# A change to a kernel

A Trainium2 kernel in Tile. Each change is traced through the code before it is run; then its result is given, and at the end why.

## The reference

~~~python
import jax, jax.numpy as jnp
from jax import lax
import numpy as np
D_MODEL = 1024
BATCH = 1
SEQ = 512
DEPTH = 2
GRID_W = 64
NA_WIN_ROWS = 8
NA_WIN_COLS = 16
NA_HEADS = 16
NA_HEAD_DIM = D_MODEL // NA_HEADS
MLA_HEADS = 16
MLA_Q_RANK = 384
MLA_KV_RANK = 256
MLA_NOPE = 64
MLA_ROPE = 32
MLA_V = 64
ROPE_BASE = 10000.0
Q_BLOCK = 128
PLE_DIM = 256
EPS = 1e-6
N_MIXERS = 2
N_A = (DEPTH + 1) // 2
N_B = DEPTH // 2
kernel_name = "hybrid_natten_mla_encoder"
def rmsnorm(x, g):
    xf = x.astype(jnp.float32)
    y = xf * lax.rsqrt(jnp.mean(xf * xf, axis=-1, keepdims=True) + EPS)
    return (y * g.astype(jnp.float32)).astype(x.dtype)
def rope_tables(seq, dim):
    inv = 1.0 / (ROPE_BASE ** (jnp.arange(0, dim, 2, dtype=jnp.float32) / dim))
    ang = jnp.arange(seq, dtype=jnp.float32)[:, None] * inv[None, :]
    return jnp.cos(ang), jnp.sin(ang)
def apply_rope(x, cos, sin):
    x1, x2 = jnp.split(x, 2, axis=-1)
    c = cos[None, :, None, :].astype(x.dtype)
    s = sin[None, :, None, :].astype(x.dtype)
    return jnp.concatenate([x1 * c - x2 * s, x1 * s + x2 * c], axis=-1)
def neighbourhood_attention(q, k, v, rpb):
    B, S, H, dh = q.shape
    rows = S // GRID_W
    kr = min(NA_WIN_ROWS, rows)
    kc = NA_WIN_COLS
    qg = q.reshape(B, rows, GRID_W, H, dh)
    kg = k.reshape(B, rows, GRID_W, H, dh)
    vg = v.reshape(B, rows, GRID_W, H, dh)
    cols = jnp.arange(GRID_W)
    col_start = jnp.clip(cols - kc // 2, 0, GRID_W - kc)
    col_idx = col_start[:, None] + jnp.arange(kc)[None, :]
    col_off = col_idx - cols[:, None] + (NA_WIN_COLS - 1)
    scale = dh ** -0.5
    def row_block(r):
        rs = jnp.clip(r - kr // 2, 0, rows - kr)
        q_r = lax.dynamic_index_in_dim(qg, r, axis=1, keepdims=False)
        k_band = lax.dynamic_slice_in_dim(kg, rs, kr, axis=1)
        v_band = lax.dynamic_slice_in_dim(vg, rs, kr, axis=1)
        k_win = k_band[:, :, col_idx]
        v_win = v_band[:, :, col_idx]
        row_off = rs + jnp.arange(kr) - r + (NA_WIN_ROWS - 1)
        bias = rpb[:, row_off[:, None, None], col_off[None, :, :]]
        bias = bias.transpose(0, 2, 1, 3).astype(jnp.float32)
        s = jnp.einsum('bwhd,biwjhd->bhwij', q_r, k_win).astype(jnp.float32) * scale
        s = (s + bias[None]).reshape(B, H, GRID_W, kr * kc)
        pr = jax.nn.softmax(s, axis=-1).reshape(B, H, GRID_W, kr, kc).astype(v.dtype)
        return jnp.einsum('bhwij,biwjhd->bwhd', pr, v_win)
    o = lax.map(row_block, jnp.arange(rows))
    return o.transpose(1, 0, 2, 3, 4).reshape(B, S, H, dh)
def block_attention(q, k, v):
    B, S, H, dqk = q.shape
    nb = S // Q_BLOCK
    qb = q.reshape(B, nb, Q_BLOCK, H, dqk).transpose(1, 0, 2, 3, 4)
    scale = dqk ** -0.5
    def one(qblk):
        s = jnp.einsum('bqhd,bkhd->bhqk', qblk, k).astype(jnp.float32) * scale
        pr = jax.nn.softmax(s, axis=-1).astype(v.dtype)
        return jnp.einsum('bhqk,bkhd->bqhd', pr, v)
    o = lax.map(one, qb)
    return o.transpose(1, 0, 2, 3, 4).reshape(B, S, H, v.shape[-1])
def mixer_na(xn, w_in, rpb, w_out):
    B, S, _ = xn.shape
    hd = NA_HEADS * NA_HEAD_DIM
    q, k, v, z = jnp.split(xn @ w_in, 4, axis=-1)
    shp = (B, S, NA_HEADS, NA_HEAD_DIM)
    o = neighbourhood_attention(q.reshape(shp), k.reshape(shp), v.reshape(shp), rpb)
    return (o.reshape(B, S, hd) * jax.nn.silu(z)) @ w_out
def mixer_mla(xn, w_in, q_norm, w_qb, kv_norm, w_kvb, w_out):
    B, S, _ = xn.shape
    H = MLA_HEADS
    c_q, c_kv, k_rope, z = jnp.split(
        xn @ w_in, [MLA_Q_RANK, MLA_Q_RANK + MLA_KV_RANK, MLA_Q_RANK + MLA_KV_RANK + MLA_ROPE], axis=-1)
    cos, sin = rope_tables(S, MLA_ROPE)
    q = (rmsnorm(c_q, q_norm) @ w_qb).reshape(B, S, H, MLA_NOPE + MLA_ROPE)
    q_nope, q_pe = jnp.split(q, [MLA_NOPE], axis=-1)
    q_pe = apply_rope(q_pe, cos, sin)
    kv = (rmsnorm(c_kv, kv_norm) @ w_kvb).reshape(B, S, H, MLA_NOPE + MLA_V)
    k_nope, v = jnp.split(kv, [MLA_NOPE], axis=-1)
    k_pe = apply_rope(k_rope[:, :, None, :], cos, sin)
    k = jnp.concatenate([k_nope, jnp.broadcast_to(k_pe, (B, S, H, MLA_ROPE))], axis=-1)
    q = jnp.concatenate([q_nope, q_pe], axis=-1)
    o = block_attention(q, k, v)
    return (o.reshape(B, S, H * MLA_V) * jax.nn.silu(z)) @ w_out
def setup_inputs(seed: int = 0) -> dict:
    key = jax.random.key(seed)
    ks = jax.random.split(key, 20)
    f32 = jnp.float32
    def w(k, shape, fan_in):
        return jax.random.normal(k, shape, f32) * fan_in ** -0.5
    def gain(k, shape):
        return 1.0 + 0.05 * jax.random.normal(k, shape, f32)
    na_in = 4 * NA_HEADS * NA_HEAD_DIM
    mla_in = MLA_Q_RANK + MLA_KV_RANK + MLA_ROPE + MLA_HEADS * MLA_V
    return {
        "x": jax.random.normal(ks[0], (BATCH, SEQ, D_MODEL), f32),
        "p": jax.random.normal(ks[1], (DEPTH, BATCH, SEQ, PLE_DIM), f32),
        "norm_g": gain(ks[2], (DEPTH, D_MODEL)),
        "na_w_in": w(ks[3], (N_A, D_MODEL, na_in), D_MODEL),
        "na_rpb": 0.1 * jax.random.normal(ks[4], (N_A, NA_HEADS, 2 * NA_WIN_ROWS - 1, 2 * NA_WIN_COLS - 1), f32),
        "na_w_out": w(ks[5], (N_A, NA_HEADS * NA_HEAD_DIM, D_MODEL), NA_HEADS * NA_HEAD_DIM),
        "mla_w_in": w(ks[6], (N_B, D_MODEL, mla_in), D_MODEL),
        "mla_q_norm": gain(ks[7], (N_B, MLA_Q_RANK)),
        "mla_w_qb": w(ks[8], (N_B, MLA_Q_RANK, MLA_HEADS * (MLA_NOPE + MLA_ROPE)), MLA_Q_RANK),
        "mla_kv_norm": gain(ks[9], (N_B, MLA_KV_RANK)),
        "mla_w_kvb": w(ks[10], (N_B, MLA_KV_RANK, MLA_HEADS * (MLA_NOPE + MLA_V)), MLA_KV_RANK),
        "mla_w_out": w(ks[11], (N_B, MLA_HEADS * MLA_V, D_MODEL), MLA_HEADS * MLA_V),
        "ple_norm": gain(ks[12], (DEPTH, D_MODEL)),
        "ple_w_gate": w(ks[13], (DEPTH, D_MODEL, D_MODEL), D_MODEL),
        "ple_w_proj": w(ks[14], (DEPTH, PLE_DIM, D_MODEL), PLE_DIM),
        "final_norm": gain(ks[15], (D_MODEL,)),
    }
def reference(x, p, norm_g, na_w_in, na_rpb, na_w_out, mla_w_in, mla_q_norm, mla_w_qb,
              mla_kv_norm, mla_w_kvb, mla_w_out, ple_norm, ple_w_gate, ple_w_proj, final_norm):
    for i in range(DEPTH):
        xn = rmsnorm(x, norm_g[i])
        j = i // N_MIXERS
        if i % N_MIXERS == 0:
            y = mixer_na(xn, na_w_in[j], na_rpb[j], na_w_out[j])
        else:
            y = mixer_mla(xn, mla_w_in[j], mla_q_norm[j], mla_w_qb[j],
                          mla_kv_norm[j], mla_w_kvb[j], mla_w_out[j])
        h = x + y
        gate = jax.nn.sigmoid(rmsnorm(h, ple_norm[i]) @ ple_w_gate[i])
        x = h + gate * (p[i] @ ple_w_proj[i])
    return rmsnorm(x, final_norm)
_drawn_inputs = setup_inputs
def setup_inputs(seed=0):
    import zlib
    import numpy as np
    out = dict(_drawn_inputs(seed))
    spreads = {}
    factors = {'norm_g': 6.554, 'na_rpb': 8.0, 'mla_q_norm': 8.0, 'mla_kv_norm': 8.0, 'ple_norm': 99.981}
    for name, (base, spread) in spreads.items():
        noise = np.random.default_rng([zlib.crc32(name.encode()), seed]).standard_normal(out[name].shape)
        drawn = base * np.exp(spread * noise) if base else spread * noise
        out[name] = __import__('jax').numpy.asarray(drawn.astype(out[name].dtype))
    for name, factor in factors.items():
        out[name] = (out[name] * factor).astype(out[name].dtype)
    return out
~~~

## The kernel

This version passes the check below. Parts that the changes do not touch are left out, as marked.

~~~python
from contextlib import ExitStack
import concourse.bass as bass
import concourse.tile as tile
from concourse import mybir
F32 = mybir.dt.float32
F32R = mybir.dt.float32r
AF = mybir.ActivationFunctionType
ALU = mybir.AluOpType
AX = mybir.AxisListType
PSUM = bass.MemoryType.PSUM
P = 128
S = 512
D = 1024
NT = S // P
KD = D // P
H = 16
EPS = 1e-6
NEG = -3.0e38
QSC = 96.0 ** -0.5
def win(t, r0, r1, off, dims):
    b = t[r0:r1]
    return bass.AP(tensor=b.tensor, offset=b.offset + off, ap=[list(b.ap[0])] + [list(d) for d in dims])
class Trunk:
    def __init__(self, tc, ctx, a, dbg=None):
        self.tc, self.nc, self.a = tc, tc.nc, a
        self.dbg = dbg or {}
        nc = self.nc
        ec = ctx.enter_context
        self.const = ec(tc.tile_pool(name="const", bufs=1))
        self.big = ec(tc.tile_pool(name="big", bufs=8))
        self.zp = ec(tc.tile_pool(name="zp", bufs=8))
        self.wp = ec(tc.tile_pool(name="wp", bufs=4))
        self.ps = ec(tc.tile_pool(name="ps", bufs=2, space=PSUM))
        self.ident = self.const.tile([P, P], F32, name="ident")
        nc.sync.dma_start(self.ident, a["ident"])
# ... lines 36 to 42 stand in the diff
        t = self.ps.tile([P, S], F32, name="ps_" + tag, tag=tag)
# ... lines 44 to 52 stand in the diff
        hi = pool.tile([P, 1024], F32R, name="whi", tag="whi", bufs=self.wxn if extra else 3)
        lo = pool.tile([P, 1024], F32R, name="wlo", tag="wlo", bufs=self.wxn if extra else 3)
        nc.scalar.activation(hi[:, :n], raw[:, :n], AF.Copy)
        nc.gpsimd.tensor_tensor(out=lo[:, :n], in0=raw[:, :n], in1=hi[:, :n].bitcast(F32), op=ALU.subtract)
        return hi, lo
    def split(self, hi, lo, src, scale=1.0):
        nc = self.nc
        nc.scalar.activation(hi, src, AF.Copy, scale=scale)
        if scale == 1.0:
            nc.vector.tensor_tensor(out=lo, in0=src, in1=hi.bitcast(F32), op=ALU.subtract)
        else:
            nc.vector.scalar_tensor_tensor(lo, src, scale, hi.bitcast(F32), op0=ALU.mult, op1=ALU.subtract)
    def move(self, dst, src):
        self.nc.sync.dma_start(dst.bitcast(F32), src.bitcast(F32))
    def mms(self, out, terms):
        nc = self.nc
        n = len(terms)
        for i, (l, r) in enumerate(terms):
            last = nc.tensor.matmul(out, l, r, start=i == 0, stop=i == n - 1)
        return last
    def rms(self, dst, src, g, n):
        nc = self.nc
        ss = self.small.tile([P, 1], F32, name="ss", tag="ss")
        rs = self.small.tile([P, 1], F32, name="rs", tag="rs")
        nc.scalar.activation(dst, src, AF.Square, accum_out=ss)
        nc.vector.tensor_scalar(ss, ss, 1.0 / n, EPS, op0=ALU.mult, op1=ALU.add)
        nc.gpsimd.tensor_tensor(out=rs, in0=ss, in1=self.half, op=ALU.pow)
        nc.vector.scalar_tensor_tensor(dst, src, rs, g, op0=ALU.mult, op1=ALU.mult)
    def bcast(self, pool, ap, n, name, tag=None, bufs=None):
        t = pool.tile([P, n], F32, name=name, tag=tag or name, bufs=bufs or 1)
        self.nc.sync.dma_start(t, bass.AP(tensor=ap.tensor, offset=ap.offset, ap=[[0, P], [1, n]]))
        return t
    def transposes(self, blocks):
        t = self.psum("T")
        for i, b in enumerate(blocks):
            self.nc.tensor.transpose(t[:, i * P:(i + 1) * P], b, self.ident)
        return t
    def rows_to_cols(self, xn, dst):
        for g in range(2):
            t = self.transposes([xn[:, (4 * g + i) * P:(4 * g + i + 1) * P] for i in range(4)])
            hi, lo = dst(g)
            self.split(hi, lo, t.rearrange("p (a b) -> p a b", a=4))
    def proj_T(self, out, w, xT):
        whi, wlo = w
        xh, xl = xT
        t = []
        W = lambda a, k: a[:, k * P:(k + 1) * P]
        X = lambda a, k: a[k // 4][:, k % 4, :]
        t += [(W(whi, k), X(xh, k)) for k in range(KD)]
        t += [(W(whi, k), X(xl, k)) for k in range(KD)]
        t += [(W(wlo, k), X(xh, k)) for k in range(KD)]
        return self.mms(out, t)
    def z_phase(self, wap, xT):
        zs = []
        for j in range(8):
            w = self.load_w(wap[j], 1024)
            ps = self.psum("mm")
            self.proj_T(ps, w, xT)
            z = self.zp.tile([P, S], F32, name="z", tag="z")
            self.nc.scalar.activation(z, ps, AF.Silu)
            zs.append(z)
        return zs
    def finish_pair(self, pool, OA, OB, z, oT, j):
# ... lines 116 to 118 left out
        nc.scalar.activation(tmp[0:64], OA[64:128], AF.Copy)
        nc.vector.tensor_tensor(out=u[0:64], in0=OA[0:64], in1=tmp[0:64], op=ALU.add)
        nc.scalar.activation(tmp[64:128], OB[0:64], AF.Copy)
        nc.vector.tensor_tensor(out=u[64:128], in0=OB[64:128], in1=tmp[64:128], op=ALU.add)
        nc.gpsimd.tensor_tensor(out=u, in0=u, in1=z, op=ALU.mult)
        hi = oT[0][j // 4][:, j % 4, :]
        lo = oT[1][j // 4][:, j % 4, :]
        nc.scalar.activation(hi, u, AF.Copy)
        nc.gpsimd.tensor_tensor(out=lo, in0=u, in1=hi.bitcast(F32), op=ALU.subtract)
# ... lines 128 to 132 left out
    def na_heads(self, pool, xT, zs, oT):
# ... lines 134 to 137 left out
        def project(j):
            if j % 2 == 0:
                g = j // 2
                wv = [self.load_w(a["na_v"][g, c], 1024) for c in range(2)]
                vts = V[g] = []
                for kt in range(4):
                    ps = self.psum("mm")
                    W = lambda s, k: wv[k // 4][s][:, (k % 4) * 256:(k % 4 + 1) * 256]
                    t = [(X(xh, k, kt), W(0, k)) for k in range(KD)]
                    t += [(X(xl, k, kt), W(0, k)) for k in range(KD)]
                    t += [(X(xh, k, kt), W(1, k)) for k in range(KD)]
                    self.mms(ps[:, :256], t)
                    vt = pool.tile([P, S], F32R, name="vt", tag="vt", bufs=8)
                    self.v_split(vt, ps[:, :256])
                    vts.append(vt)
            wq = self.load_w(a["na_qk"][j], 1024)
            psq = self.psum("mm")
# ... lines 155 to 157 left out
            nc.scalar.activation(sa[0:64], psq[0:64], AF.Copy, scale=0.125)
            nc.scalar.activation(sb[64:128], psq[64:128], AF.Copy, scale=0.125)
            nc.vector.scalar_tensor_tensor(sa[64:128], psq[0:64], 0.125, sa[0:64].bitcast(F32),
                                           op0=ALU.mult, op1=ALU.subtract)
            nc.vector.scalar_tensor_tensor(sb[0:64], psq[64:128], 0.125, sb[64:128].bitcast(F32),
                                           op0=ALU.mult, op1=ALU.subtract)
            s0 = []
            for s in (sa, sb):
# ... lines 166 to 168 left out
                s0.append(e0)
            wk = self.load_w(a["na_qk"][8 + j], 1024)
            psk = self.psum("mm")
            last = self.proj_T(psk, wk, xT)
# ... lines 173 to 175 left out
            nc.scalar.activation(da[0:64], psk[0:64], AF.Copy)
            nc.scalar.activation(da[64:128], psk[0:64], AF.Copy)
            nc.scalar.activation(db[64:128], psk[64:128], AF.Copy)
            nc.scalar.activation(db[0:64], psk[64:128], AF.Copy)
            nc.vector.tensor_tensor(out=kl[0:64], in0=psk[0:64], in1=da[0:64].bitcast(F32), op=ALU.subtract)
            nc.vector.tensor_tensor(out=kl[64:128], in0=psk[64:128], in1=db[64:128].bitcast(F32), op=ALU.subtract)
            A[j] = (sa, sb), s0, (da, db), kl
            return last
        def attend(j):
            sq, s0, dk, kl = A.pop(j)
            O = []
            for e in range(2):
                c = (2 * j + e) % 4 * P
                O.append(self.na_head(pool, 2 * j + e, sq[e], s0[e], dk[e], kl, 64 * e,
                                      [vt[:, c:c + P] for vt in V[j // 2]]))
            self.finish_pair(pool, O[0], O[1], zs[j], oT, j)
        last = project(0)
        for j in range(8):
            if j < 7:
                last = project(j + 1)
            attend(j)
        return last.ins
    def na_head(self, pool, h, sq, s0, dk, kl, r0, vh):
# ... lines 199 to 201 left out
        ex = pool.tile([P, 896], F32, name="ex", tag="ex", bufs=2)
# ... lines 203 to 206 left out
        for half in range(2):
            sp = self.psum("S")
# ... lines 209 to 220 left out
            for i in range(2):
                qt = 2 * half + i
                c = slice(qt, qt + 1)
                if qt == 0:
                    for r, sc in ((slice(0, 64), slice(0, 128)), (slice(64, 128), slice(128, 256))):
                        nc.vector.tensor_tensor_reduce(out=ex[r, 0:P], in0=sp[r, sc], in1=bias[r, 0:P], scale=1.0,
                                                       scalar=NEG, op0=ALU.add, op1=ALU.max, accum_out=mx[r, c])
                else:
                    nc.vector.tensor_tensor_reduce(out=ex[:, ecol(qt)], in0=sp[:, i * 256:(i + 1) * 256],
                                                   in1=bias[:, P:], scale=1.0, scalar=NEG, op0=ALU.add, op1=ALU.max,
                                                   accum_out=mx[:, c])
            hs = slice(2 * half, 2 * half + 2)
            nc.vector.tensor_scalar(mx[:, hs], mx[:, hs], -1.0, None, op0=ALU.mult)
            for i in range(2):
                qt = 2 * half + i
                e = ex[:, ecol(qt)]
                nc.scalar.activation(e, e, AF.Exp, bias=mx[:, qt:qt + 1], accum_out=sm[:, qt:qt + 1])
            nc.vector.reciprocal(rc[:, hs], sm[:, hs])
            for i in range(2):
                qt = 2 * half + i
                e = ex[:, ecol(qt)]
                nc.gpsimd.tensor_tensor(out=e, in0=e, in1=rc[:, qt:qt + 1].to_broadcast([P, e.shape[1]]), op=ALU.mult)
        pts = []
        E = lambda qt, s: ex[:, 256 * qt - 128 + s * P:256 * qt + s * P]
        for blocks in ([(0, ex[0:64, 0:P]), (64, E(1, 0)), (192, E(1, 1)), (320, E(2, 0))],
                       [(0, E(2, 1)), (128, E(3, 0)), (256, E(3, 1)), (384, ex[64:128, 0:P])]):
            t = self.psum("T")
            for c, b in blocks:
                r = b.shape[0]
                i = self.ident[64:128, 64:128] if c == 384 else self.ident[0:r, 0:r]
                nc.tensor.transpose(t[:, c:c + r], b, i)
            ph = pool.tile([P, S], F32R, name="ph", tag="pt", bufs=8)
            pl = pool.tile([P, S], F32R, name="pl", tag="pt", bufs=8)
            self.split(ph[:, :448], pl[:, :448], t[:, :448])
            pts.append((ph, pl))
        O = self.psum("O")
        n = 0
        for kt, o, g, c in ((0, 0, 0, 0), (2, 192, 1, 0), (1, 64, 0, 192), (3, 320, 1, 256)):
            w = 192 if kt in (0, 3) else 256
            for s in pts[g]:
                nc.tensor.matmul(O[:, o:o + w], vh[kt], s[:, c:c + w], start=n == 0, stop=n == 7,
                                 skip_group_check=True)
                n += 1
        return O
    @staticmethod
    def by_chunk(L, W):
        m = []
        for c in range(4):
            for s, r in ((0, 0), (1, 0), (0, 1)):
                m += [(L(s, k), W(r, k)) for k in (2 * c, 2 * c + 1)]
        return m
# ... lines 272 to 278 stand in the diff
                W = lambda s, k: ws[k // 2][s][:, (k % 2) * S:(k % 2 + 1) * S]
                m = self.by_chunk(L, W)
                with self.tc.issue_after(last_mm):
                    self.mms(ps, m)
                r = res[t][:, n * S:(n + 1) * S]
# ... lines 284 to 316 stand in the diff
                    after(t)
    def mla_c(self, pool, xT, cT, sets):
        nc, a = self.nc, self.a
        tok = pool.tile([P, NT, 2, 16], F32, name="tok", tag="tok", bufs=1)
        nc.sync.dma_start(tok, a["rope_tok"])
        gq = self.bcast(pool, a["q_norm"], 384, "gq")
        gkv = self.bcast(pool, a["kv_norm"], 256, "gkv")
        cs = [pool.tile([P, 672], F32, name=f"c{t}", tag="c", bufs=4) for t in range(NT)]
# ... lines 325 to 331 stand in the diff
                self.mms(ps[:, :wn], self.by_chunk(lambda s, k: L(xT[s], k, t), W))
                nc.scalar.activation(cs[t][:, w0:w0 + wn], ps[:, :wn], AF.Copy)
        slab_h = pool.tile([P, S], F32R, name="slab_h", tag="slab", bufs=2)
        slab_l = pool.tile([P, S], F32R, name="slab_l", tag="slab", bufs=2)
        for t in range(NT):
            c = cs[t]
            cn = pool.tile([P, 768], F32, name="cn", tag="cn", bufs=1)
            self.rms(cn[:, 0:384], c[:, 0:384], gq, 384)
            self.rms(cn[:, 384:640], c[:, 384:640], gkv, 256)
            cos, sin = tok[:, t, 0, :], tok[:, t, 1, :]
            x1, x2 = c[:, 640:656], c[:, 656:672]
            tp = pool.tile([P, 64], F32, name="tp", tag="tp", bufs=2)
            nc.vector.memset(cn[:, 640:672], 0.0)
            nc.vector.memset(cn[:, 736:768], 0.0)
            nc.vector.tensor_tensor(out=tp[:, 0:16], in0=x1, in1=cos, op=ALU.mult)
            nc.vector.tensor_tensor(out=tp[:, 16:32], in0=x2, in1=sin, op=ALU.mult)
            nc.vector.tensor_tensor(out=tp[:, 32:48], in0=x1, in1=sin, op=ALU.mult)
            nc.vector.tensor_tensor(out=tp[:, 48:64], in0=x2, in1=cos, op=ALU.mult)
            for b in (672, 704):
                nc.vector.tensor_tensor(out=cn[:, b:b + 16], in0=tp[:, 0:16], in1=tp[:, 16:32], op=ALU.subtract)
                nc.vector.tensor_tensor(out=cn[:, b + 16:b + 32], in0=tp[:, 32:48], in1=tp[:, 48:64], op=ALU.add)
            t1 = self.transposes([cn[:, i * P:(i + 1) * P] for i in range(4)])
            self.split(cT[0][:, 0:4, t * P:(t + 1) * P], cT[1][:, 0:4, t * P:(t + 1) * P],
                       t1.rearrange("p (a b) -> p a b", a=4))
            t2 = self.transposes([cn[:, i * P:(i + 1) * P] for i in range(4, 6)])
            self.split(cT[0][:, 4, t * P:(t + 1) * P], cT[1][:, 4, t * P:(t + 1) * P], t2[:, 0:P])
            self.split(slab_h[:, t * P:(t + 1) * P], slab_l[:, t * P:(t + 1) * P], t2[:, P:2 * P])
        for st in sets:
            for s, sl in enumerate((slab_h, slab_l)):
                self.move(st["ke"][s][64:96], sl[64:96])
                self.move(st["ko"][s][0:64], sl[0:64])
                self.move(st["qo"][s][0:32], sl[0:32])
    def mla_heads(self, pool, cT, sets, zs, oT):
        nc, a = self.nc, self.a
        rc_t = pool.tile([P, S], F32, name="rope_c", tag="rope_c", bufs=1)
        rs_t = pool.tile([P, S], F32, name="rope_s", tag="rope_s", bufs=1)
        nc.sync.dma_start(rc_t, a["rope_c"])
        nc.sync.dma_start(rs_t, a["rope_s"])
        swap = [(i + 16) % 32 for i in range(32)]
        ch, cl = cT
        def qproj(out, w, o):
            W = lambda s, k: w[s][:, o + k * P:o + (k + 1) * P]
            self.mms(out, [(W(0, k), ch[:, k, :]) for k in range(3)] + [(W(0, k), cl[:, k, :]) for k in range(3)]
                     + [(W(1, k), ch[:, k, :]) for k in range(3)])
        def kproj(out, w, o):
            W = lambda s, k: w[s][:, o + k * P:o + (k + 1) * P]
            return self.mms(out, [(W(0, k), ch[:, 3 + k, :]) for k in range(2)]
                            + [(W(0, k), cl[:, 3 + k, :]) for k in range(2)]
                            + [(W(1, k), ch[:, 3 + k, :]) for k in range(2)])
        R, V, W_, A = {}, {}, {}, {}
        def group(g):
            wr = self.load_w(a["mla_qr"][g], 384)
            psr = self.psum("mm")
            qproj(psr, wr, 0)
            xr = pool.tile([P, S], F32, name="xr", tag="ex", bufs=4)
            sw = pool.tile([P, S], F32, name="sw", tag="ex", bufs=4)
            nc.scalar.activation(xr, psr, AF.Copy)
            nc.vector.stream_shuffle(sw, xr, swap)
            nc.vector.tensor_tensor(out=xr, in0=psr, in1=rc_t, op=ALU.mult)
            nc.gpsimd.tensor_tensor(out=sw, in0=sw, in1=rs_t, op=ALU.mult)
# ... lines 392 to 394 left out
            nc.scalar.activation(rh, xr, AF.Copy)
            nc.gpsimd.tensor_tensor(out=rl, in0=xr, in1=rh.bitcast(F32), op=ALU.subtract)
            R[g] = rh, rl
            wkv = self.load_w(a["mla_kv"][g], 1024)
            vts = []
            for t in range(NT):
                ps = self.psum("mm")
                L = lambda s, k: cT[s][:, 3 + k, t * P:(t + 1) * P]
                W = lambda s, k: wkv[s][:, 512 + k * 256:512 + (k + 1) * 256]
                self.mms(ps[:, :256], [(L(0, k), W(0, k)) for k in range(2)] + [(L(1, k), W(0, k)) for k in range(2)]
                         + [(L(0, k), W(1, k)) for k in range(2)])
                vt = pool.tile([P, S], F32R, name="vt", tag="vt", bufs=8)
                self.v_split(vt, ps[:, :256])
                vts.append(vt)
            V[g] = vts
            W_[g] = wkv, self.load_w(a["mla_qn"][g], 768)
        def project(j):
            g, jj = j // 2, j % 2
            wkv, wn = W_[g]
            rh, rl = R[g]
            st = sets[j % 2]
            qe, qo, ke, ko = st["qe"], st["qo"], st["ke"], st["ko"]
            psq = self.psum("mm")
            qproj(psq, wn, jj * 384)
            for dst, r in ((qe, slice(0, 64)), (qo, slice(64, 128))):
                self.split(dst[0][r], dst[1][r], psq[r], QSC)
            for s, rr in enumerate((rh, rl)):
                self.move(qe[s][64:96], rr[64 * jj:64 * jj + 32])
                self.move(qo[s][32:64], rr[64 * jj + 32:64 * jj + 64])
            psk = self.psum("mm")
            last = kproj(psk, wkv, jj * 256)
            for dst, r in ((ke, slice(0, 64)), (ko, slice(64, 128))):
                self.split(dst[0][r], dst[1][r], psk[r])
            A[j] = (qe, qo), (ke, ko)
            return last
        def attend(j):
            q, k = A.pop(j)
            O = []
            for e in range(2):
                c = (2 * j + e) % 4 * P
                O.append(self.mla_head(pool, q[e], k[e], (96, 128)[e], [vt[:, c:c + P] for vt in V[j // 2]]))
            self.finish_pair(pool, O[0], O[1], zs[j], oT, j)
        group(0)
        last = project(0)
        for j in range(8):
            if j < 7:
                if j % 2 == 1:
                    group((j + 1) // 2)
                last = project(j + 1)
            attend(j)
        return last.ins
    def mla_head(self, pool, q, k, kk, vh):
        nc = self.nc
        mx = self.small.tile([P, 4], F32, name="mx", tag="mx")
        sm = self.small.tile([P, 4], F32, name="sm", tag="sm")
        rc = self.small.tile([P, 4], F32, name="rc", tag="rc")
        ph, pl = self.bigtile("pt_hi"), self.bigtile("pt_lo")
        for qt in range(NT):
            sp = self.psum("S")
            Q = lambda s: q[s][0:kk, qt * P:(qt + 1) * P]
            K = lambda s: k[s][0:kk, :]
            self.mms(sp, [(Q(0), K(0)), (Q(0), K(1)), (Q(1), K(0))])
            c = slice(qt, qt + 1)
            nc.vector.reduce_max(mx[:, c], sp, axis=AX.X, negate=True)
            ex = pool.tile([P, S], F32, name="ex", tag="ex", bufs=4)
            nc.scalar.activation(ex, sp, AF.Exp, bias=mx[:, c], accum_out=sm[:, c])
            nc.vector.reciprocal(rc[:, c], sm[:, c])
            nc.gpsimd.tensor_tensor(out=ex, in0=ex, in1=rc[:, c].to_broadcast([P, S]), op=ALU.mult)
            t = self.transposes([ex[:, i * P:(i + 1) * P] for i in range(4)])
            self.split(ph[:, :, qt * P:(qt + 1) * P], pl[:, :, qt * P:(qt + 1) * P],
                       t.rearrange("p (a b) -> p a b", a=4))
        O = self.psum("O")
        self.mms(O, [(vh[kt], ph[:, kt, :]) for kt in range(4)] + [(vh[kt], pl[:, kt, :]) for kt in range(4)])
        return O
    def run(self):
        tc, nc, a = self.tc, self.nc, self.a
        xT = ([self.bigtile(f"xh{g}") for g in range(2)], [self.bigtile(f"xl{g}") for g in range(2)])
        def colsT(xT, t):
            return lambda g: (xT[0][g][:, :, t * P:(t + 1) * P], xT[1][g][:, :, t * P:(t + 1) * P])
        with tc.tile_pool(name="pre", bufs=4, reuse_waits="tile") as pool:
            xt = []
            for t in range(NT):
                x = pool.tile([P, D], F32, name="x", tag="x")
                nc.sync.dma_start(x, a["x"][t])
# ... lines 479 to 484 stand in the diff
                self.rows_to_cols(xn, colsT(xT, t))
        zs = self.z_phase(a["na_z"], xT)
        oT = ([self.bigtile(f"oh{g}") for g in range(2)], [self.bigtile(f"ol{g}") for g in range(2)])
# ... lines 488 to 541 stand in the diff
def layouts(i):
    import numpy as np
    c = np.ascontiguousarray
    f = {}
    ord_ = np.arange(S).reshape(8, 64).T.reshape(S)
    f["x"] = c(i["x"][0][ord_].reshape(NT, P, D))
    f["pT"] = c(i["p"][:, 0][:, ord_].transpose(0, 2, 1).reshape(2, 2, P, S).transpose(0, 2, 1, 3).reshape(2, P, 1024))
    for n in ("norm_g", "ple_norm", "final_norm"):
        f[n] = c(i[n])
    f["q_norm"], f["kv_norm"] = c(i["mla_q_norm"][0]), c(i["mla_kv_norm"][0])
    def tiles(w, n):
        k, m = w.shape
        return w.reshape(k // P, P, m // n, n).transpose(2, 1, 0, 3)
    w = i["na_w_in"][0]
    f["na_qk"] = c(tiles(w[:, :2048], P).reshape(16, P, 1024))
    f["na_z"] = c(tiles(w[:, 3072:], P).reshape(8, P, 1024))
    f["na_v"] = c(tiles(w[:, 2048:3072], 256).reshape(4, P, 2, 1024).transpose(0, 2, 1, 3))
    def rows(w):
        return c(tiles(w, S).reshape(2, P, 4, 1024).transpose(0, 2, 1, 3))
    f["na_o"] = rows(i["na_w_out"][0])
    f["mla_o"] = rows(i["mla_w_out"][0])
    f["gate"] = c(np.stack([rows(i["ple_w_gate"][l]) for l in range(2)]))
    f["proj"] = c(np.stack([tiles(i["ple_w_proj"][l], S).reshape(2, P, 1024) for l in range(2)]))
    w = i["mla_w_in"][0]
    f["mla_c0"] = c(tiles(w[:, :384], 384).reshape(P, 4, 768).transpose(1, 0, 2))
    f["mla_c1"] = c(tiles(w[:, 384:672], 288).reshape(P, 4, 576).transpose(1, 0, 2))
    f["mla_z"] = c(tiles(w[:, 672:], P).reshape(8, P, 1024))
    w = i["mla_w_qb"][0].reshape(384, H, 96)
    nope = c(w[:, :, :64]).reshape(384, 1024)
    rope = c(w[:, :, 64:]).reshape(384, 512)
    f["mla_qn"] = c(tiles(nope, P).reshape(4, 2, P, 384).transpose(0, 2, 1, 3).reshape(4, P, 768))
    f["mla_qr"] = c(tiles(rope, P).reshape(4, P, 384))
    w = i["mla_w_kvb"][0].reshape(256, H, 128)
    kn = tiles(c(w[:, :, :64]).reshape(256, 1024), P).reshape(4, 2, P, 256).transpose(0, 2, 1, 3).reshape(4, P, 512)
    vv = tiles(c(w[:, :, 64:]).reshape(256, 1024), 256).reshape(4, P, 512)
    f["mla_kv"] = c(np.concatenate([kn, vv], axis=2))
    rpb = i["na_rpb"][0]
    qi = np.arange(P)[:, None]
    bias = np.full((H, P, 384), NEG, np.float32)
    def put(o, q, k):
        qr, qc, kr, kc = q % 8, q // 8, k % 8, k // 8
        st = np.clip(qc - 8, 0, 48)
        ok = (kc >= st) & (kc < st + 16)
        a0, a1 = np.broadcast_arrays(kr - qr + 7, kc - qc + 15)
        qq, ss = np.nonzero(ok)
        bias[:, qq, o + ss] = rpb[:, a0[qq, ss], a1[qq, ss]]
    put(0, np.where(qi < 64, qi, qi + 384), np.where(qi < 64, 0, 384) + np.arange(P)[None])
# ... lines 589 to 594 left out
    f["rope_tok"] = c(np.stack([cos, sin], 1).reshape(NT, P, 2, 16).transpose(1, 0, 2, 3))
# ... lines 596 to 598 left out
def kernel(**inputs):
# ... lines 600 to 606 left out
    a["out"] = nc.dram_tensor("out", (NT, P, D), F32, kind="ExternalOutput").ap()
    a["mla_c"] = [a["mla_c0"], a["mla_c1"]]
# ... lines 609 to 611 left out
    out = np.empty((1, S, D), np.float32)
    out[0, ord_] = r.results[0]["out"].reshape(S, D)
    return out
~~~

## The check

Each version is built for the chip and then run in the instruction-level simulator with its race detector on. The run must end, and the outputs must be finite and agree with the reference within bounds. A version can fail by a data race, a semaphore race, a deadlock, NaN or inf, wrong values, a read of memory that it has not written, or a refusal by the build. The simulator fills memory that was never written with NaN and refuses most reads of bytes that still belong to an earlier tile. Tile gives a tile its slot at its first write; tiles of one tag take their slots in the order in which the code first writes them, while other ready work may be reordered; a deadlock over slots is found when the kernel is built. The race detector takes semaphore waits and drains, with what follows from them, as order. Queue order serves between TensorE's matmuls and transposes, except in the row-tile case below; on another engine it does not order a compute instruction's write after an earlier compute instruction's read, whatever the distance. It also counts as data races, when nothing orders them, two engines on one PSUM bank and 32-partition quadrant, reads included; two matmuls from different row tiles of one tiling mode into one bank and quadrant; and two Pool instructions in which different Q7 cores both read or both write the same 16 partitions, the cores being counted from each operand's start partition. A wait on an engine's compute instruction covers its earlier compute instructions. Most reads of SBUF or PSUM bytes last written under another tensor's name are refused, padding included.

## Change 1, to the kernel above

~~~diff
--- before.py
+++ after.py
@@ -36,7 +36,10 @@
         self.half = self.const.tile([P, 1], F32, name="half")
         nc.vector.memset(self.half, -0.5)
         self.small = ec(tc.tile_pool(name="small", bufs=8))
-        self.wx, self.wn, self.wxn = None, 0, 0
+        self.wx, self.wxn = None, 0
+        dram = ec(tc.tile_pool(name="dram", bufs=4, space=bass.MemoryType.DRAM))
+        self.spill = [dram.tile([P, D], F32, name=f"spill{t}") for t in range(NT)]
+        self.pe = [[dram.tile([P, D], F32, name=f"pe{l}{t}") for t in range(NT)] for l in range(2)]
     def bigtile(self, name):
         return self.big.tile([P, 4, S], F32R, name=name, tag="big")
     def psum(self, tag, shape=(P, S)):
@@ -44,9 +47,6 @@
         return t
     def load_w(self, ap, n, extra=False):
         nc = self.nc
-        if extra:
-            extra = self.wn % (3 + self.wxn) >= 3
-            self.wn += 1
         pool = self.wx if extra else self.wp
         raw = self.wp.tile([P, 1024], F32, name="wraw", tag="wraw", bufs=3)
         nc.sync.dma_start(raw[:, :n], ap)
@@ -272,7 +272,7 @@
     def out_proj(self, wap, oT, res, after, last_mm):
         nc = self.nc
         for n in range(2):
-            ws = [self.load_w(wap[n, c], 1024, extra=True) for c in range(4)]
+            ws = [self.load_w(wap[n, c], 1024, extra=n == 1 or c == 3) for c in range(4)]
             for t in range(NT):
                 ps = self.psum("S" if n == 0 and t >= 2 else "mm")
                 L = lambda s, k: oT[s][k // 4][:, k % 4, t * P:(t + 1) * P]
@@ -284,33 +284,33 @@
                 nc.vector.tensor_tensor(out=r, in0=ps, in1=r, op=ALU.add)
                 if n == 1:
                     after(t)
+    def ple(self, pool, layer, tag, bufs):
+        nc, a = self.nc, self.a
+        pT = self.load_w(a["pT"][layer], 1024)
+        for n in range(2):
+            wj = self.load_w(a["proj"][layer, n], 1024)
+            for t in range(NT):
+                pp = self.psum("mm")
+                L = lambda s, k: pT[s][:, k * S + t * P:k * S + (t + 1) * P]
+                W = lambda s, k: wj[s][:, k * S:(k + 1) * S]
+                self.mms(pp, [(L(s, k), W(r, k)) for s, r in ((0, 0), (1, 0), (0, 1)) for k in range(2)])
+                o = pool.tile([P, S], F32, name="pe", tag=tag, bufs=bufs)
+                nc.scalar.activation(o, pp, AF.Copy)
+                nc.sync.dma_start(self.pe[layer][t][:, n * S:(n + 1) * S], o)
     def gate_phase(self, pool, layer, hnT, res, after):
         nc, a = self.nc, self.a
-        praw = self.wp.tile([P, 1024], F32, name="praw", tag="wraw", bufs=3)
-        nc.sync.dma_start(praw, a["pT"][layer])
-        ph = pool.tile([P, 1024], F32R, name="p_hi", tag="p_hi", bufs=1)
-        pl = pool.tile([P, 1024], F32R, name="p_lo", tag="p_lo", bufs=1)
-        nc.scalar.activation(ph, praw, AF.Copy)
-        nc.gpsimd.tensor_tensor(out=pl, in0=praw, in1=ph.bitcast(F32), op=ALU.subtract)
         for n in range(2):
-            ws = [self.load_w(a["gate"][layer, n, c], 1024, extra=True) for c in range(4)]
-            wj = self.load_w(a["proj"][layer, n], 1024, extra=True)
+            ws = [self.load_w(a["gate"][layer, n, c], 1024, extra=n == 1 or c == 3) for c in range(4)]
             for t in range(NT):
                 ps = self.psum("mm")
                 L = lambda s, k: hnT[t][:, s * KD + k, :]
                 W = lambda s, k: ws[k // 2][s][:, (k % 2) * S:(k % 2 + 1) * S]
                 self.mms(ps, self.by_chunk(L, W))
-                sg = pool.tile([P, S], F32, name="sg", tag="sg", bufs=3)
+                sg = pool.tile([P, S], F32, name="sg", tag="sg", bufs=2)
                 nc.scalar.activation(sg, ps, AF.Sigmoid)
-                pp = self.psum("S")
-                pT = (ph, pl)
-                L2 = lambda s, k: pT[s][:, k * S + t * P:k * S + (t + 1) * P]
-                W2 = lambda s, k: wj[s][:, k * S:(k + 1) * S]
-                m = [(L2(0, k), W2(0, k)) for k in range(2)]
-                m += [(L2(1, k), W2(0, k)) for k in range(2)]
-                m += [(L2(0, k), W2(1, k)) for k in range(2)]
-                self.mms(pp, m)
-                nc.vector.tensor_tensor(out=sg, in0=pp, in1=sg, op=ALU.mult)
+                pe = pool.tile([P, S], F32, name="pe", tag="pe", bufs=3)
+                nc.sync.dma_start(pe, self.pe[layer][t][:, n * S:(n + 1) * S])
+                nc.vector.tensor_tensor(out=sg, in0=pe, in1=sg, op=ALU.mult)
                 r = res[t][:, n * S:(n + 1) * S]
                 nc.vector.tensor_tensor(out=r, in0=r, in1=sg, op=ALU.add)
                 if n == 1:
@@ -325,7 +325,7 @@
         xh, xl = xT
         L = lambda s, k, t: s[k // 4][:, k % 4, t * P:(t + 1) * P]
         for part, (w0, wn) in enumerate(((0, 384), (384, 288))):
-            ws = [self.load_w(a["mla_c"][part][c], 2 * wn, extra=True) for c in range(4)]
+            ws = [self.load_w(a["mla_c"][part][c], 2 * wn, extra=c == 3) for c in range(4)]
             for t in range(NT):
                 ps = self.psum("mm")
                 W = lambda s, k: ws[k // 2][s][:, (k % 2) * wn:(k % 2 + 1) * wn]
@@ -479,6 +479,7 @@
                 xt.append(x)
                 if t == 0:
                     g0 = self.bcast(pool, a["norm_g"][0], D, "g0")
+            self.ple(pool, 0, "pe", 3)
             for t in range(NT):
                 xn = pool.tile([P, D], F32, name="xn", tag="xn", bufs=2)
                 self.rms(xn, xt[t], g0, D)
@@ -488,54 +489,52 @@
         with tc.tile_pool(name="na", bufs=2, reuse_waits="tile") as pool:
             last = self.na_heads(pool, xT, zs, oT)
         x1T = None
-        with tc.tile_pool(name="dram", bufs=4, space=bass.MemoryType.DRAM) as dram:
-            spill = [dram.tile([P, D], F32, name=f"spill{t}") for t in range(NT)]
-            for layer in range(2):
-                with tc.tile_pool(name=f"out{layer}", bufs=4, reuse_waits="tile") as pool:
-                    self.wx, self.wn, self.wxn = pool, 0, 4
-                    res = []
-                    for t in range(NT):
-                        r = pool.tile([P, D], F32, name="r", tag="r")
-                        nc.sync.dma_start(r, a["x"][t] if layer == 0 else spill[t])
-                        res.append(r)
-                    gp = self.bcast(pool, a["ple_norm"][layer], D, "gp")
-                    gn = self.bcast(pool, a["norm_g"][1] if layer == 0 else a["final_norm"], D, "gn")
-                    hnT = {}
-                    def norm_h(t):
-                        hn = pool.tile([P, D], F32, name="hn", tag="xn", bufs=2)
-                        self.rms(hn, res[t], gp, D)
-                        hnT[t] = self.big.tile([P, 2 * KD, P], F32R, name="hnT", tag="big")
-                        self.rows_to_cols(hn, lambda g: (hnT[t][:, 4 * g:4 * g + 4, :],
-                                                         hnT[t][:, KD + 4 * g:KD + 4 * g + 4, :]))
-                    self.out_proj(a["na_o"] if layer == 0 else a["mla_o"], oT, res, norm_h, last)
-                    if layer == 0:
-                        x1T = ([self.bigtile(f"x1h{g}") for g in range(2)], [self.bigtile(f"x1l{g}") for g in range(2)])
-                        def done(t):
-                            nc.sync.dma_start(spill[t], res[t])
-                            xn = pool.tile([P, D], F32, name="x1n", tag="xn", bufs=2)
-                            self.rms(xn, res[t], gn, D)
-                            self.rows_to_cols(xn, colsT(x1T, t))
-                    else:
-                        def done(t):
-                            y = pool.tile([P, D], F32, name="y", tag="xn", bufs=2)
-                            self.rms(y, res[t], gn, D)
-                            nc.sync.dma_start(a["out"][t], y)
-                    self.gate_phase(pool, layer, hnT, res, done)
-                if layer == 1:
-                    break
-                with tc.tile_pool(name="mla", bufs=2, reuse_waits="tile") as pool:
-                    cT = [pool.tile([P, 5, S], F32R, name=f"cT{s}", tag="cT", bufs=2) for s in range(2)]
-                    sets = []
-                    for i in range(2):
-                        sets.append({n: [pool.tile([P, S], F32R, name=f"{n}{i}{s}", tag="qk", bufs=16)
-                                         for s in range(2)] for n in ("qe", "qo", "ke", "ko")})
-                    with tc.tile_pool(name="mlac", bufs=2, reuse_waits="tile") as cpool:
-                        self.wx, self.wn, self.wxn = cpool, 0, 2
-                        self.mla_c(cpool, x1T, cT, sets)
-                    zs = self.z_phase(a["mla_z"], x1T)
-                    oT = ([self.bigtile(f"o1h{g}") for g in range(2)], [self.bigtile(f"o1l{g}") for g in range(2)])
-                    with tc.tile_pool(name="mlah", bufs=2, reuse_waits="tile") as hpool:
-                        last = self.mla_heads(hpool, cT, sets, zs, oT)
+        for layer in range(2):
+            with tc.tile_pool(name=f"out{layer}", bufs=4, reuse_waits="tile") as pool:
+                self.wx, self.wxn = pool, 5
+                res = []
+                for t in range(NT):
+                    r = pool.tile([P, D], F32, name="r", tag="r")
+                    nc.sync.dma_start(r, a["x"][t] if layer == 0 else self.spill[t])
+                    res.append(r)
+                gp = self.bcast(pool, a["ple_norm"][layer], D, "gp")
+                gn = self.bcast(pool, a["norm_g"][1] if layer == 0 else a["final_norm"], D, "gn")
+                hnT = {}
+                def norm_h(t):
+                    hn = pool.tile([P, D], F32, name="hn", tag="xn", bufs=2)
+                    self.rms(hn, res[t], gp, D)
+                    hnT[t] = self.big.tile([P, 2 * KD, P], F32R, name="hnT", tag="big")
+                    self.rows_to_cols(hn, lambda g: (hnT[t][:, 4 * g:4 * g + 4, :],
+                                                     hnT[t][:, KD + 4 * g:KD + 4 * g + 4, :]))
+                self.out_proj(a["na_o"] if layer == 0 else a["mla_o"], oT, res, norm_h, last)
+                if layer == 0:
+                    x1T = ([self.bigtile(f"x1h{g}") for g in range(2)], [self.bigtile(f"x1l{g}") for g in range(2)])
+                    def done(t):
+                        nc.sync.dma_start(self.spill[t], res[t])
+                        xn = pool.tile([P, D], F32, name="x1n", tag="xn", bufs=2)
+                        self.rms(xn, res[t], gn, D)
+                        self.rows_to_cols(xn, colsT(x1T, t))
+                else:
+                    def done(t):
+                        y = pool.tile([P, D], F32, name="y", tag="xn", bufs=2)
+                        self.rms(y, res[t], gn, D)
+                        nc.sync.dma_start(a["out"][t], y)
+                self.gate_phase(pool, layer, hnT, res, done)
+            if layer == 1:
+                break
+            with tc.tile_pool(name="mla", bufs=2, reuse_waits="tile") as pool:
+                cT = [pool.tile([P, 5, S], F32R, name=f"cT{s}", tag="cT", bufs=2) for s in range(2)]
+                sets = []
+                for i in range(2):
+                    sets.append({n: [pool.tile([P, S], F32R, name=f"{n}{i}{s}", tag="qk", bufs=16)
+                                     for s in range(2)] for n in ("qe", "qo", "ke", "ko")})
+                with tc.tile_pool(name="mlac", bufs=2, reuse_waits="tile") as cpool:
+                    self.wx, self.wxn = cpool, 2
+                    self.mla_c(cpool, x1T, cT, sets)
+                zs = self.z_phase(a["mla_z"], x1T)
+                oT = ([self.bigtile(f"o1h{g}") for g in range(2)], [self.bigtile(f"o1l{g}") for g in range(2)])
+                with tc.tile_pool(name="mlah", bufs=2, reuse_waits="tile") as hpool:
+                    last = self.mla_heads(hpool, cT, sets, zs, oT)
 def trunk_kernel(tc, a):
     with ExitStack() as ctx:
         Trunk(tc, ctx, a).run()
~~~

### Trace

1. Hunks in order.
 - `__init__`: drops `self.wn`; opens a DRAM pool for the whole kernel with `self.spill` (4 tiles) and `self.pe` (2 layers by 4 tiles, each [P, D]).
 - `load_w`: the modulo on `self.wn` goes; `extra` alone now picks `self.wx` or `self.wp`.
 - `out_proj`: `extra=n == 1 or c == 3`.
 - New method `ple`: computes p @ ple_w_proj for one layer through PSUM tag "mm" and an SBUF tile "pe", into `self.pe[layer][t]`.
 - `gate_phase`: the praw/p_hi/p_lo block, `wj` and the `pp` matmuls go; a tile "pe" is loaded from `self.pe[layer][t]`; "sg" goes from 3 to 2 buffers.
 - `mla_c`: `extra=c == 3`.
 - `run`, pre pool: adds `self.ple(pool, 0, "pe", 3)`.
 - `run`, the rest: one nesting level less, `self.spill` for `spill`, `self.wxn` 5 in the out pools and 2 in mlac.

2. DRAM tiles in `__init__`. Does a shared tag make 12 tiles compete for 4 slots? The calls give no tag and give distinct names, `spill0..3`, `pe00..pe13`. The constants `ident` and `half` likewise sit untagged in a pool with `bufs=1` and live together in the passing code, so the name separates them. HBM space is no concern for 12 tiles of 512 KiB. The pool lives for the whole kernel through `ec`.

3. `load_w`. Is `self.wn` read anywhere else in print? Its uses were in `__init__`, `load_w` and `run`, all replaced. With `extra=False` the pool is `self.wp`, whi/wlo 3 buffers. With `extra=True` it is `self.wx` with `bufs=self.wxn`. `ple` is called in the pre pool while `self.wx` is None, but all its loads have `extra` False, so None is never used.

4. Slots of the weights in `out_proj`. For n=0, c=0,1,2 take the three slots of `wp` and c=3 takes slot 0 of `wx`. For n=1, c=0..3 take `wx` slots 1..4. That is five in `wx`, matching `wxn` 5. The first group needs `wp` slots held by the last loads of the heads phase; those are released after the projections. `issue_after(last_mm)` puts these matmuls behind that last projection, which itself does not wait on them.
 In `gate_phase`, n=0 takes `wp` 0..2, free once the n=0 group of `out_proj` finished, and one `wx` slot, also from that group. n=1 takes the four slots of `out_proj` n=1, free after its t=3 matmul. The `after(t)` work (norm_h) does not need new weights. No cycle follows.

5. Slots in `mla_c`. Part 0: c=0..2 in `wp`, c=3 in `wx` slot 0. Part 1: c=0..2 wait for the `wp` slots, released by part 0's fourth matmul group; c=3 takes `wx` slot 1. `wxn` 2 suffices. Part 0's matmuls need nothing of part 1.

6. `ple` for layer 0. `pT` takes one of three `wp` slots for the whole call, `wj` for n=0 the second, `wj` for n=1 the third; all three fit. Shapes: `a["pT"][0]` is [128, 1024], two k blocks of 512 tokens, and `L` slices k*512 + t*128, 128 wide; `W` slices 512 columns. First trip t=0, n=0: six matmuls give [128, 512] in one bank. Last trip n=1, t=3: columns 384..512 and 896..1024 of pT. The terms are hi·hi, lo·hi and hi·lo, the same three products as before. `start` is on the first matmul only. ScalarE copies PSUM to an SBUF F32 tile, and the DMA goes from SBUF to DRAM, legal on each side. PSUM tag "mm" has two buffers and each tile is released by the copy.
 The tile "pe" has three buffers, released by the DMA. `z_phase` follows with `load_w` on the same `wp` slots; these free up when `ple` ends.

7. `gate_phase`, layer 0. Who writes `self.pe[0][t][:, n*512:(n+1)*512]`? `ple(pool, 0, ...)`: for n=0 the left halves of t=0..3, for n=1 the right halves. All eight halves are covered. The DMA skill page says that the same queue does not order a read after a write and that the completion semaphore does; Tile places that semaphore for a tracked DRAM tile. The multiply `in0=pe, in1=sg` has two SBUF inputs both starting at partition 0, so the different-quadrant case does not arise. The PSUM read is gone from this instruction. "sg" with two buffers is released after the add into `r`.

8. Space in the out pool, as growth is small: before r 16, gp and gn 8, xn 8, sg 6, whi/wlo 32, p_hi/p_lo 8, 78 KiB; after 16 + 8 + 8 + 4 + pe 6 + 40 = 82 KiB. Outside it big 64, zp 16, wp 36, const and small under 2: about 200 KiB against roughly 208 KiB. It fits with more than 5 KiB to spare. The pre pool gains 6 KiB on a smaller total.

9. `gate_phase`, layer 1. The line reads `self.pe[1][t]`, first `nc.sync.dma_start(pe, self.pe[layer][t][:, n * S:(n + 1) * S])` with layer=1, t=0, n=0. Which line writes it? The only write to any `self.pe` tile is the last line of `ple`, with the index `layer` passed in. Calls of `ple` in print: one, `self.ple(pool, 0, "pe", 3)`. Can an unseen line hold another? `ple` is a new name, so a call must be an added line, and every added line stands in the diff. Hunk offsets agree: the mla_c hunk is 325 to 325, so nothing is added between; the run hunk shifts 479 to 479 and then 488 to 489, just the one call. The last hunk prints the whole layer loop, including `self.mla_c(...)`, `self.z_phase(a["mla_z"], x1T)`, `mla_heads`, and has no `self.ple(..., 1, ...)`. Before the change, `gate_phase` itself loaded `a["pT"][layer]` and `a["proj"][layer, n]`, so layer 1 was served; that block is removed.

10. What follows. All four tiles `pe10..pe13` have no writer under any schedule. The read of layer 1 finds bytes that no instruction filled. If it went through unnoticed, the NaN fill would multiply into `sg`, then `r`, then the output.

11. The `spill` tiles: `done(t)` of layer 0 writes `self.spill[t]` and layer 1 loads it whole; written before read, under one name.

12. Weighing. Slots, space, PSUM tags and layer 0 close. The one fault is certain on every schedule: layer 1 loads `self.pe[1][t]`, which no line writes. The expected first sign is a refused read of never-written memory; NaN in the output or a refusal by the builder over a tile without a write are the lesser possibilities, as is a dependency wait that never resolves.

Verdict before the run: it reads memory that it has not written, or goes out of bounds (chance of passing: 3 in 100).

### Result

The version produced NaN or inf.

~~~text
NonfiniteError: pe10_87 has 65536 nan elements, 100%
~~~

## Trying a fix

Step 9 found this fault. `pe10_87` is the tile `self.pe[1][0]`, and 65536 is 128 by 512, the half row that the first load of layer 1 in `gate_phase` takes; all of it is the NaN fill, since `ple` runs for layer 0 only.

~~~diff
--- before.py
+++ after.py
@@ -481,4 +481,5 @@
                     g0 = self.bcast(pool, a["norm_g"][0], D, "g0")
             self.ple(pool, 0, "pe", 3)
+            self.ple(pool, 1, "pe", 3)
             for t in range(NT):
                 xn = pool.tile([P, D], F32, name="xn", tag="xn", bufs=2)
~~~

The second call writes both halves of `pe10` to `pe13` before anything reads them, from the same pool and tags, so SBUF does not grow. Its `pT` and two `wj` reuse the three `wp` slots in order, each held only by earlier matmuls of layer 0, so no cycle appears. The DRAM tiles have distinct names. A second fault late in layer 1 remains possible. Chance of passing: 89 in 100.

The patched version passed the check.

The run confirms that the layer-1 tiles, once written, leave no second fault that the check finds; the patched version was not run on a chip. The patch cures the fault and keeps the whole change. It gives up a later place for the layer-1 product: its three weight loads now stand ahead of those of `z_phase` in the shared `wp` slots. Another place, which was not run, is after the `rows_to_cols` loop in the same pool.

## Why change 1 failed

The rule is in the code and the check: every layer that reads a buffer needs a writer first, and the simulator fills memory that was never written with NaN. In the kernel before the change, `gate_phase` loaded `a["pT"][layer]` and `a["proj"][layer, n]` itself, so layer 1 was served. By the code, a chip would be harmed too: the gate would multiply whatever bytes HBM held there, and that product goes into the output.

The trace in hindsight. Step 9 decided it, by comparing the layer index of the one call with the index that is read, and by showing from the hunk offsets that no call could be hidden. The cause was reached correctly.

One step is false in its detail. Step 12 says "The expected first sign is a refused read of never-written memory"; the check instead reported NaN, which step 12 had ranked lower and step 10 had described.

The failing run settles the doubts in step 12 whether the build would refuse a tile without a writer or a wait would never resolve: the program was built and the layer-1 read was reached. The space sum of step 8, recounted as 78 KiB before and 82 KiB after, holds.

To carry over. When a change moves per-layer work out of a shared phase into a helper that fills a buffer, list the calls of the helper by layer index and compare them with the indices that the phase reads.
